# A change to a kernel

A Trainium2 kernel in raw Bass. Each change is traced through the code before it is run; then its result is given, and at the end why.

## The inputs

From the reference program:

~~~python
D_MODEL = 1024
BATCH = 1
SEQ = 512
DEPTH = 2
N_MIXERS = 2
N_ATTN_LAYERS = (DEPTH + 1) // 2
N_POOL_LAYERS = DEPTH // 2
N_HEADS = 8
HEAD_DIM = D_MODEL // (2 * N_HEADS)
V_DIM = 2 * HEAD_DIM
QK_WIDTH = 2 * N_HEADS * HEAD_DIM
ROT_DIM = HEAD_DIM // 4
ROPE_THETA = 500000.0
Q_BLOCK = 128
SUBLN_EPS = 1e-5
POOL_WINDOWS = (2, 4, 8, 16)
N_POOL_GROUPS = len(POOL_WINDOWS)
POOL_GROUP_DIM = D_MODEL // N_POOL_GROUPS
N_GROUPS = 4
EXPERTS_PER_GROUP = 8
N_EXPERTS = N_GROUPS * EXPERTS_PER_GROUP
TOP_K = 2
D_EXPERT = D_MODEL // 2
MOE_BLOCK = 128
ROUTER_BIAS_SCALE = 0.01
DEEPNORM_ALPHA = (2 * DEPTH) ** 0.25
DEEPNORM_BETA = (8 * DEPTH) ** -0.25
LN_EPS = 1e-5
DEPTH_2 = 1
CHUNK = 64
ATT_HEADS = 8
HEAD_DIM_2 = 64
ATT_WIDTH = ATT_HEADS * HEAD_DIM_2
LRU_WIDTH = D_MODEL - ATT_WIDTH
LRU_BLOCKS = 8
LRU_BLOCK_DIM = LRU_WIDTH // LRU_BLOCKS
CONV_WIDTH = 4
LRU_C = 8.0
TOP_K_INNER = 2
D_EXPERT_2 = 256
RMS_EPS = 1e-6
IN_COLS = sum(IN_SIZES)
def setup_inputs(seed=0):
    out = dict(first_inputs(seed))
    for name, value in second_inputs(seed + 1).items():
        if name != "x":
            out[name + "_2"] = value
    return out
def setup_inputs(seed=0):
    import zlib
    import numpy as np
    out = dict(_drawn_inputs(seed))
    spreads = {}
    factors = {'pool_scale': 3.202,
     'moe_b_grp_router': 6.057,
     'moe_b_exp_router': 3.154,
     'b_a_2': 8.0,
     'b_x_2': 8.0,
     'b_group_2': 8.0,
     'b_inner_2': 4.156}
    for name, (base, spread) in spreads.items():
        noise = np.random.default_rng([zlib.crc32(name.encode()), seed]).standard_normal(out[name].shape)
        drawn = base * np.exp(spread * noise) if base else spread * noise
        out[name] = __import__('jax').numpy.asarray(drawn.astype(out[name].dtype))
    for name, factor in factors.items():
        out[name] = (out[name] * factor).astype(out[name].dtype)
    return out
~~~

## The kernel

This version passes the check below. Parts that the changes do not touch are left out, as marked.

~~~python
import concourse.bass as bass
from concourse import mybir
from contextlib import ExitStack
D = 1024
S = 512
P = 128
T = S // P
K = D // P
E = 32
NG = 4
BLK = 64
MAIN = 64
# ... lines 13 to 24 left out
def weight_plan(w):
# ... lines 26 to 31 left out
    def rows(name, ap, width):
        for n in range(width // 512):
            for kk in range(2):
                add(name, ap[512 * kk:512 * kk + 512, 512 * n:512 * n + 512].rearrange("(k p) n -> p k n", p=P))
    rows("v", w["qkv"][:, 2 * D:3 * D], D)
    for pair in range(4):
        cols("qk", w["qkv"], 256 * pair)
        cols("qk", w["qkv"], D + 256 * pair)
    rows("wo", w["wo"], D)
# ... lines 41 to 45 left out
    rows("pout", w["pout"], D)
# ... lines 47 to 57 left out
    rows("out2", w["out2"], D)
    first["moe2"] = len(units)
    return units, first
def program(nc, t):
# ... lines 62 to 74 left out
    y_rows = nc.dram_tensor("y_rows", (rows_, D), f32, kind="Internal").ap()
    with ExitStack() as c:
# ... lines 77 to 83 left out
        h = sb("h", [P, T, D])
        hT = sb("hT", [P, K, S])
        ring = [sb(f"ring{i}", [P, UW]) for i in range(UNITS)]
        work = sb("work", [P, 18432])
# ... lines 88 to 92 left out
        bank = [c.enter_context(nc.psum_tensor(f"bank{i}", [P, 512], f32)) for i in range(8)]
        lnp = work[:, 16384:18432]
        def wk(lo, n, parts=(0, P)):
            return work[parts[0]:parts[1], lo:lo + n]
# ... lines 97 to 124 left out
        class Steps:
            def __init__(self, name, buffers, used, base, first_row):
                self.slot, self.sel = sem(f"{name}_slot"), sem(f"{name}_sel")
                self.xt, self.xT, self.sg = sem(f"{name}_xt"), sem(f"{name}_xT"), sem(f"{name}_sg")
                self.hg, self.ht, self.hT = sem(f"{name}_hg"), sem(f"{name}_ht"), sem(f"{name}_hT")
# ... lines 130 to 133 left out
            def at_mixture(self, l):
                self.n0, self.x0, self.sel0 = E * l, (E + 2) * l, (E // 2 + 2) * l
# ... lines 136 to 142 left out
        class Mixture:
            def __init__(self, l):
                self.l, self.F, self.base = l, FDIM[l], first[f"moe{l}"]
                self.upb = 6 if self.F == 512 else 3
                self.ov_units = sem(f"ov{l}_units")
                self.ov = Steps(f"ov{l}", 1, sem(f"ov{l}_used"), 1, E)
            def main(self):
# ... lines 150 to 153 left out
        steps = Steps("main", 2, units_used, 0, 0)
# ... lines 155 to 161 left out
                self.lam_in, self.lam_ex, self.var = sem("at_lam_in"), sem("at_lam_ex"), sem("at_var")
                self.std = sem("at_std")
                self.ckp, self.ck = sem("at_ckp"), sem("at_ck")
        class Pooling:
            def __init__(self):
                self.u, self.p, self.g = sem("po_u"), sem("po_p"), sem("po_g")
                self.y = sem("po_y")
        class Second:
            def __init__(self):
                self.copied, self.conv, self.pairs = sem("b2_copied"), sem("b2_conv"), sem("b2_pairs")
                self.sp_in, self.sp_e, self.decay = sem("b2_sp_in"), sem("b2_sp_e"), sem("b2_decay")
                self.tau, self.m2, self.mult = sem("b2_tau"), sem("b2_m2"), sem("b2_mult")
                self.free, self.f, self.f_in = sem("b2_free"), sem("b2_f"), sem("b2_f_in")
                self.f_e, self.c, self.lruT = sem("b2_f_e"), sem("b2_c"), sem("b2_lruT")
        par, at, po, b2 = Parameters(), Attention(), Pooling(), Second()
        ln3_done = sem("ln3_done")
        norm_var, norm_std = sem("norm_var"), sem("norm_std")
        def waits(eng, step_sem):
            count = [0]
            def link(ins):
                count[0] += 1
                ins.then_inc(step_sem, 1)
                eng.wait_ge(step_sem, count[0])
            return link
        def wait_unit(eng, u):
            eng.wait_ge(unit_loaded[u % UNITS], 16 * (u // UNITS + 1))
        t_units = [u for n in ("qk", "pin", "rec", "gate", "q2", "k2")
                   for u in range(first[n], first[n] + {"qk": 8, "pin": 4}.get(n, 2))]
        b_halves = [first[n] + 2 * i for n, k in (("v", 2), ("wo", 2), ("pout", 2), ("v2", 1), ("out2", 2))
                    for i in range(k)]
        def wait_half(eng, u, half):
            if half:
                eng.wait_ge(units_used, u + 1)
            else:
                eng.wait_ge(half_unit, t_units.index(u) + 1)
        def wait_tile(eng, u, tt):
            if tt == T - 1:
                eng.wait_ge(units_used, u + 2)
            else:
                eng.wait_ge(tile_done, 3 * b_halves.index(u) + tt + 1)
        def over_blocks(eng, body):
            for s in range(TURN):
                body(0, s)
            with eng.Fori(1, E // TURN) as i:
                for s in range(TURN):
                    body(i, s)
        sel = [wk(512 * i, 512).rearrange("p (t n) -> p t n", t=T) for i in range(2)]
        xgT = [wk(1024 + 1024 * i, 1024).rearrange("p (k n) -> p k n", k=K) for i in range(2)]
        pos = wk(7572, T * (E + 4)).rearrange("p (t n) -> p t n", t=T)
        rowA = wk(7716, T * E).rearrange("p (t n) -> p t n", t=T)
        oslot = wk(7844, T)
        sg, hg = wk(3072, 512, (BLK, P)), wk(3584, 512, (BLK, P))
        hgT = wk(4096, 256)
        ysb = [wk(4352 + 512 * i, 512) for i in range(2)]
        wr = wk(5376, 288).rearrange("p (k n) -> p k n", k=K)
        rbias = wk(5664, 36)
        logit = wk(5700, 144).rearrange("p (t n) -> p t n", t=T)
        gpad = wk(5844, 32).rearrange("p (t n) -> p t n", t=T)
        g8 = wk(5876, 32).rearrange("p (t n) -> p t n", t=T)
        e8 = wk(5908, 32).rearrange("p (t n) -> p t n", t=T)
        emask = wk(5940, 128).rearrange("p (t n) -> p t n", t=T)
        em = wk(6068, 128).rearrange("p (t n) -> p t n", t=T)
        hot1 = wk(6196, 128).rearrange("p (t n) -> p t n", t=T)
        hot2 = wk(6324, 128).rearrange("p (t n) -> p t n", t=T)
        hots = wk(6452, 128).rearrange("p (t n) -> p t n", t=T)
        rank = wk(6580, 128).rearrange("p (t n) -> p t n", t=T)
        rowE = wk(6708, 128).rearrange("p (t n) -> p t n", t=T)
        nblk, ovend, ovdiff, zero32 = (wk(6836 + 32 * i, 32) for i in range(4))
        ovcmp = wk(6964, 512).rearrange("p (j n) -> p j n", j=16)
        def over_tiles(v, n):
            return v.unsqueeze(1).to_broadcast([P, T, n])
        def over_last(v, n):
            return v.unsqueeze(2).to_broadcast([P, v.shape[1], n])
        ovf = wk(7476, 17)
        tokf = wk(7500, 64)
        wts = wk(7564, 8).rearrange("p (k t) -> p k t", k=2)
        ygat = [[wk(8192 + 2048 * i + 1024 * k, 1024) for k in range(2)] for i in range(T)]
        hn = wk(8192, 8192).rearrange("p (t d) -> p t d", t=T)[:, :, 0:D]
        rms0_gain = wk(1024, D)
        def dealt(v, k):
            return v.rearrange("p (k q) -> p q k", k=k)
        def as_dealt(v, k):
            return v.rearrange("p (q k) -> p q k", k=k)
        GU, DN, XT, HT, RT, CT = bank[0], bank[1], [bank[2], bank[6]], bank[3], bank[4], bank[5]
        v1 = wk(0, 4096).rearrange("p (t d) -> p t d", t=T)
        o1 = wk(4096, 4096).rearrange("p (t d) -> p t d", t=T)
        qT = [wk(8192 + 512 * i, 512) for i in range(4)]
        kT = [wk(10240 + 512 * i, 512) for i in range(4)]
        prob = [wk(12288 + 512 * i, 512) for i in range(2)]
        abuf = [wk(13312 + 512 * i, 512) for i in range(2)]
        aT = wk(14336, 512)
        raw = [wk(14848 + 512 * i, 512) for i in range(2)]
        rtmp = wk(15872, 512)
        ropec, ropes = wk(16384, 512), wk(16896, 512)
        subg = sm(0, 128)
        lamv = sm(128, 256).rearrange("p (a n) -> p a n", a=4)
        stats = sm(384, 12).rearrange("p (a n) -> p a n", a=2)
        mv = sm(396, 8).rearrange("p (t n) -> p t n", t=T)
        rstd = sm(404, 4)
        mx, negmax = sm(408, 2), sm(410, 2)
        rs, rr = sm(412, 2), sm(414, 2)
        lam = sm(416, 4)
        sumsq = sm(420, 32).rearrange("p (t n) -> p t n", t=T)
        orstd = sm(452, 32).rearrange("p (t n) -> p t n", t=T)
        rstd2 = sm(484, 4)
        ojunk = sb("ojunk", [P, P])[:, :]
        PAD = 16
        uT = wk(0, K * (S + PAD)).rearrange("p (k n) -> p k n", k=K)
        win = [wk(4224 + 1056 * i, 1056).rearrange("p (k n) -> p k n", k=2) for i in range(2)]
        pT = wk(6336, 4096).rearrange("p (k n) -> p k n", k=K)
        yT = wk(10432, 4096).rearrange("p (k n) -> p k n", k=K)
        pscale = sm(0, 8)
        def quad(lo):
            return wk(lo, 2048).rearrange("p (k n) -> p k n", k=4)
        bx, br, bi, bg, be = (quad(2048 * i) for i in range(5))
        q2T, k2T, v2 = quad(10240), quad(12288), quad(14336)
        fb = [wk(lo, 512, (0, 8)) for lo in (16384, 16896, 17920, 14336)]
        lg2, p2T = [wk(512 * i, 512) for i in range(3)], [wk(1536 + 512 * i, 512) for i in range(2)]
        p2, ckb = [wk(2560 + 512 * i, 512) for i in range(2)], [wk(3584 + 512 * i, 512) for i in range(2)]
        att2 = wk(4608, 2048).rearrange("p (t d) -> p t d", t=T)
        score2 = [bank[0], bank[1], bank[6]]
        negmax2 = sm(128, 3)
        wab = wk(17408, 512).rearrange("p (a c n) -> p a c n", a=2, c=4)
        convp = sm(0, 32)
        wf = sm(32, 64).rearrange("p (k n) -> p k n", k=K)
        bfg = sm(96, 1, (0, 8))
        spl = sm(100, 20)
        rs2, rr2 = sm(160, 4), sm(164, 4)
        taps = convp[:, 0:16].rearrange("p (w c) -> p w c", w=4)
        SERIES = 8
        R_REC, R_GATE, R_F, R_Q, R_LRU, R_K, R_V, R_END = 0, 4, 8, 9, 13, 21, 25, 29
        block = c.enter_context(nc.Block())
        @block.sync
        def _(sp):
            def load(u):
                if u >= UNITS:
                    sp.wait_ge(units_used, u - UNITS + 1)
                sp.dma_start(ring[u % UNITS][:, :], units[u]).then_inc(unit_loaded[u % UNITS], 16)
            def expert_units(m, l, e):
                gate, up, down = experts[l]
                if m.F == 512:
                    for kk in range(2):
                        for a in (gate, up):
                            yield a[e].rearrange("(p k) n -> p k n", p=P)[:, 4 * kk:4 * kk + 4, :]
                    for kk in range(2):
                        yield down[e].rearrange("(p k) n -> p k n", p=P)[:, 2 * kk:2 * kk + 2, :]
                else:
                    for a in (gate, up):
                        yield a[e].rearrange("(p k) n -> p k n", p=P)
                    yield down[e].rearrange("(p k) n -> p k n", p=P)
            def mixture(l):
                m = moe[l]
                def body(i, s):
                    for q, src in enumerate(expert_units(m, l, TURN * i + s)):
                        u = m.base + m.upb * s + q
                        sp.wait_ge(units_used, u - UNITS + 1 + TURN * m.upb * i)
# ... lines 318 to 361 left out
        def _(pe):
            def project_tokens(u, banks, half, th):
                v = ring[u % UNITS][:, :].rearrange("p (k n) -> p k n", k=K)
                for k in range(K):
                    mm = pe.matmul(banks[:, 256 * th:256 * th + 256], v[:, k, 128 * half:128 * half + 128],
                                   hT[:, k, 256 * th:256 * th + 256], start=(k == 0), stop=(k == K - 1))
                if th == 1:
                    mm.then_inc(units_used if half else half_unit, 1)
            def project_turned(name, src, u0):
                s = turns[name]
                def chunks(i0, th):
                    for i in range(i0, i0 + 2):
                        if th == 0:
                            wait_unit(pe, u0 + i)
                        for half in range(2):
                            project_tokens(u0 + i, bank[2 * i + half], half, th)
# ... lines 378 to 385 left out
            def project_t(u, banks, half, ks=range(K)):
                v = ring[u % UNITS][:, :].rearrange("p (k n) -> p k n", k=K)
                for k in ks:
                    mm = pe.matmul(banks[:, :], v[:, k, 128 * half:128 * half + 128], hT[:, k, :],
                                   start=(k == 0), stop=(k == K - 1))
                    if k == K - 1:
                        mm.then_inc(units_used if half else half_unit, 1)
            def project_b(u, operand, banks):
                for kk in range(2):
                    wait_unit(pe, u + kk)
                    v = ring[(u + kk) % UNITS][:, :].rearrange("p (k n) -> p k n", k=4)
                    for tt in range(T):
                        for k in range(4):
                            mm = pe.matmul(banks[tt][:, :], operand[:, 4 * kk + k, P * tt:P * tt + P], v[:, k, :],
                                           start=(kk + k == 0), stop=(kk + k == 4))
                        if tt == T - 1:
                            mm.then_inc(units_used, 1)
                        elif kk == 1:
                            mm.then_inc(tile_done, 1)
            def turn(name, src, chunks=K, tiles=range(T)):
                s = turns[name]
                for tt in tiles:
# ... lines 408 to 411 left out
                    for kk in range(chunks // 4):
                        for k in range(4):
                            mm = pe.transpose(bank[(2 * tt + kk) % 8][:, P * k:P * k + P],
                                              src[:, tt, P * (4 * kk + k):P * (4 * kk + k) + P], ident)
                        mm.then_inc(tiles_turned, 1)
            pe.wait_ge(const_loaded, 16)
            turn("x", h)
            pe.wait_ge(tiles_copied, turns["x"].copied_all)
            for n in range(2):
                project_b(first["v"] + 2 * n, hT, bank[4 * n:4 * n + 4])
            def chunk_unit(cc):
                pair, n = cc // 4, cc % 4
                return first["qk"] + 2 * pair + n // 2, n % 2
            def head_place(hh):
                return qT[hh % 4], kT[hh % 4]
            def scores(g):
                hh, qb = g // 4, g % 4
                if qb == 0:
                    pe.wait_ge(at.rope, 4 * (hh // 2) + 3 + hh % 2)
                q_, k_ = head_place(hh)
                for m in range(2):
                    rows = slice(64 * m, 64 * m + 64)
                    pe.matmul(bank[2 + 2 * (g % 2) + m][:, 0:P * (qb + 1)], q_[rows, P * qb:P * qb + P],
                              k_[rows, 0:P * (qb + 1)], start=True, stop=True).then_inc(at.sc, 1)
            def values(g):
                hh, qb = g // 4, g % 4
                pe.wait_ge(at.a, g + 1)
                for b in range(qb + 1):
                    mm = pe.transpose(bank[6][:, P * b:P * b + P], abuf[g % 2][:, P * b:P * b + P], ident)
                mm.then_inc(at.at, 1)
                pe.wait_ge(at.aT, g + 1)
                for b in range(qb + 1):
                    mm = pe.matmul(bank[7][:, 0:P], aT[:, P * b:P * b + P], v1[:, b, P * hh:P * hh + P],
                                   start=(b == 0), stop=(b == qb))
                mm.then_inc(at.av, 1)
            def permute(cc):
                pe.wait_ge(at.raw, cc + 1)
                pe.matmul(bank[cc % 2][:, :], rope_p, raw[cc % 2], start=True, stop=True).then_inc(at.perm, 1)
            pe.wait_ge(at.v, 2 * T)
            for step in range(5 * 8):
                pair, st = step // 8, step % 8
                if pair < 4:
                    cc = 4 * pair + st // 2
                    u, half = chunk_unit(cc)
                    if st % 2 == 0:
                        if cc >= 2:
                            pe.wait_ge(at.rope, cc - 1)
                        wait_unit(pe, u)
                    project_t(u, bank[cc % 2], half, range(4 * (st % 2), 4 * (st % 2) + 4))
                if pair >= 1:
                    scores(step - 8)
                if st % 2 == 0 and 1 <= 4 * pair + st // 2 <= 16:
                    permute(4 * pair + st // 2 - 1)
                if step > 8:
                    values(step - 9)
            values(31)
            turn("o1", o1)
            pe.wait_ge(tiles_copied, turns["o1"].copied_all)
            for n in range(2):
                project_b(first["wo"] + 2 * n, hT, bank[4 * n:4 * n + 4])
            turn("mix0", hn)
            def mixture(l, before, src):
                m = moe[l]
                main = m.main()
                F, half_f = m.F, m.F // 128
                pe.wait_ge(tiles_copied, turns[before].copied_all)
                pe.wait_ge(routing.router_loaded, 64 * l + (64 if l < 2 else 112))
                for tt in range(T):
                    for k in range(K):
                        mm = pe.matmul(RT[:, 36 * tt:36 * tt + 36], hT[:, k, P * tt:P * tt + P], wr[:, k, :],
                                       start=(k == 0), stop=(k == K - 1))
                mm.then_inc(routing.logits, 1)
                pe.wait_ge(routing.onehots, l + 1)
                for tt in range(T):
                    for t0 in range(tt + 1):
                        mm = pe.matmul(CT[:, 32 * tt:32 * tt + 32], tri if t0 == tt else ones, hots[:, t0, :],
                                       start=(t0 == 0), stop=(t0 == tt))
                for t0 in range(T):
                    mm = pe.matmul(CT[:, 128:160], ones, hots[:, t0, :], start=(t0 == 0), stop=(t0 == T - 1))
                mm.then_inc(routing.ranks, 1)
                def turn_block(k, out, rows, eye):
# ... lines 493 to 505 stand in the diff
                        for kk in range(2):
                            need(2 * kk)
                            need(2 * kk + 1)
                            for k in range(4):
                                for a in range(2):
                                    v = unit(2 * kk + a).rearrange("p (k n) -> p k n", k=4)
                                    mm = pe.matmul(GU[BLK * a:BLK * a + BLK, :], xT_[:, 4 * kk + k, :], v[:, k, :],
                                                   start=(kk + k == 0), stop=(kk + k == 4))
                            mm.then_inc(b.used, 2)
                    else:
                        need(0)
                        need(1)
                        for k in range(K):
                            for a in range(2):
                                v = unit(a).rearrange("p (k n) -> p k n", k=K)
                                mm = pe.matmul(GU[BLK * a:BLK * a + BLK, 0:F], xT_[:, k, :], v[:, k, :],
# ... lines 522 to 532 stand in the diff
                        need(m.upb - F // 256 + kk)
                        v = unit(m.upb - F // 256 + kk).rearrange("p (k n) -> p k n", k=2)
                        for k in range(2):
                            for n in range(2):
                                mm = pe.matmul(DN[BLK * n:BLK * n + BLK, :], hT_[:, 2 * kk + k, :],
                                               v[:, k, 512 * n:512 * n + 512],
                                               start=(kk + k == 0), stop=(2 * kk + k == half_f - 1))
                        mm.then_inc(b.used, 1)
                pe.wait_ge(main.sel, main.sel0 + 1)
                turn_rows(main, 0, 0, P)
                turn_rows(main, 0, 1, P)
                def body(i, s):
                    pair, of_pair = s // 2, s % 2
                    def unit(q):
                        return ring[(m.base + m.upb * s + q) % UNITS][:, :]
# ... lines 548 to 557 stand in the diff
                pe.wait_ge(routing.indices, m.l + 1)
                count = pe.value_load(ovi[0:1, 16:17], min_val=0, max_val=OVF)
                with pe.If(count > 0):
                    with pe.Fori(0, count) as j:
                        pe.wait_ge(m.ov.sel, j + 1)
                        turn_rows(m.ov, 0, 0, BLK)
                        turn_rows(m.ov, 0, 1, BLK)
                        expert(m.ov, j, xgT[0][:, :, 0:BLK], 2 * j + 2, lambda q: ring[(m.base + q) % UNITS][:, :],
                               lambda q: pe.wait_ge(m.ov_units, 16 * m.upb * j + 16 * m.upb), None)
            mixture(0, "mix0", hn)
            project_turned("ffn0", h, first["pin"])
            u = first["pgrp"]
            wait_unit(pe, u)
            v = ring[u % UNITS][:, :].rearrange("p (k n) -> p k n", k=K)
            for g in range(4):
                pe.wait_ge(po.p, g + 1)
                for half in range(2):
                    for k in range(2):
                        mm = pe.matmul(bank[2 * g + half][:, :], v[:, 2 * g + k, P * half:P * half + P],
                                       pT[:, 2 * g + k, :], start=(k == 0), stop=(k == 1))
                    if g < 3 or half == 0:
                        mm.then_inc(po.g, 1)
            mm.then_inc(units_used, 1)
            pe.wait_ge(po.y, K)
            for n in range(2):
                project_b(first["pout"] + 2 * n, yT, bank[4 * n:4 * n + 4])
            turn("mix1", hn)
            mixture(1, "mix1", hn)
            project_turned("rms0", hn, first["rec"])
            def bank_of(r):
                if r >= 8:
                    pe.wait_ge(b2.copied, r - 7)
                return bank[r % 8]
            def results(name, r):
                for u in range(first[name], first[name] + 2):
                    wait_unit(pe, u)
                    for half in range(2):
                        project_t(u, bank_of(r), half)
                        r += 1
            pe.wait_ge(par.wf, 16)
            bk = bank_of(R_F)
            for k in range(K):
                mm = pe.matmul(bk[0:8, :], wf[:, k, :], hT[:, k, :], start=(k == 0), stop=(k == K - 1))
            mm.then_inc(b2.f, 1)
            results("q2", R_Q)
            pe.wait_ge(par.wab, 64)
            for ch in range(4):
                pe.wait_ge(b2.conv, ch + 1)
                for a in range(2):
                    bk = bank_of(R_LRU + 2 * ch + a)
                    for b in range(2):
                        half = slice(64 * b, 64 * b + 64)
                        mm = pe.matmul(bk[half, :], wab[half, a, ch, :], bx[half, ch, :], start=True, stop=True)
                    mm.then_inc(b2.pairs, 1)
            results("k2", R_K)
            pe.wait_ge(b2.copied, R_V - 8 + 4)
            project_b(first["v2"], hT, [bank[(R_V + tt) % 8] for tt in range(T)])
            pe.wait_ge(b2.copied, R_END)
            pe.wait_ge(b2.c, 1)
            def spread_c(hh):
                if hh >= 1:
                    pe.wait_ge(at.ck, hh)
                pe.matmul(bank[7][:, :], ident[0:8, hh:hh + 1].to_broadcast([8, P]), fb[0],
                          start=True, stop=True).then_inc(at.ckp, 1)
            def scores2(g):
                hh, qb = g // 4, g % 4
                half = slice(64 * (hh % 2), 64 * (hh % 2) + 64)
                if g >= 3:
                    pe.wait_ge(at.negmax, 64 + g - 2)
                pe.matmul(score2[g % 3][:, 0:P * (qb + 1)], q2T[half, hh // 2, P * qb:P * qb + P],
                          k2T[half, hh // 2, 0:P * (qb + 1)], start=True, stop=True).then_inc(at.sc, 1)
            def turn_p2(g):
                qb = g % 4
                pe.wait_ge(at.exp, 64 + g + 1)
                for b in range(qb + 1):
                    mm = pe.transpose(bank[2 + g % 2][:, P * b:P * b + P], p2[g % 2][:, P * b:P * b + P], ident)
                mm.then_inc(at.at, 1)
            def values2(g):
# ... lines 636 to 639 left out
                for b in range(qb + 1):
                    mm = pe.matmul(bank[4 + g % 2][:, 0:64], p2T[g % 2][:, P * b:P * b + P],
                                   v2[:, b, 64 * hh:64 * hh + 64], start=(b == 0), stop=(b == qb))
                mm.then_inc(at.av, 1)
# ... lines 644 to 658 left out
            for n in range(2):
                project_b(first["out2"] + 2 * n, hT, bank[4 * n:4 * n + 4])
# ... lines 661 to 663 left out
        def _(act):
            def turned(name, chunks=K, tiles=range(T)):
                s = turns[name]
                for tt in tiles:
                    for kk in range(chunks // 4):
                        n = chunks // 4 * tt + kk + 1
                        act.wait_ge(tiles_turned, s.copied0 + n)
                        act.activation(hT[:, 4 * kk:4 * kk + 4, P * tt:P * tt + P],
# ... lines 672 to 699 left out
            for step in range(5 * 8 + 1):
# ... lines 701 to 712 left out
                if step < 32 and step % 2:
                    cc = step // 2
                    pair, n = cc // 4, cc % 4
                    wait_half(act, first["qk"] + 2 * pair + n // 2, n % 2)
# ... lines 717 to 722 left out
            def mixture(l):
                m = moe[l]
                main = m.main()
                F = m.F
# ... lines 727 to 732 left out
                def expert(b, j, s, reuse):
                    act.wait_ge(b.used, b.base + m.upb * j + m.upb - F // 256)
                    act.activation(sg[:, 0:F], GU[0:BLK, 0:F], ACT.Silu).then_inc(b.sg, 1)
                    act.wait_ge(b.used, b.base + m.upb * j + m.upb)
                    if reuse is not None:
                        act.wait_ge(b.y_stored[s], b.store0[s] + reuse)
                    act.activation(ysb[s], DN[:, :], ACT.Copy).then_inc(b.ysb, 1)
                    act.wait_ge(b.ysb, b.n0 + j + 1)
# ... lines 741 to 744 left out
                def body(i, s):
                    first_turn = type(i) is int
                    reuse = None if first_turn and s < 2 and l == 0 else 32 * (s // 2) + 16 * TURN * i
                    expert(main, TURN * i + s, s % 2, reuse)
# ... lines 749 to 751 left out
                with act.If(count > 0):
                    for s in range(2):
                        act.wait_ge(main.y_stored[s], main.store0[s] + 32 * E // 2)
# ... lines 755 to 852 left out
        def _(dve):
# ... lines 854 to 859 left out
            def layer_norm(which, done, count0):
# ... lines 861 to 868 left out
                for tt in range(T):
                    link(dve.tensor_scalar(h[:, tt, :], h[:, tt, :], mv[:, tt, 0:1], rstd[:, tt:tt + 1],
                                           ALU.subtract, ALU.mult))
                    link(dve.tensor_tensor(h[:, tt, :], h[:, tt, :], lnp[:, 0:D], ALU.mult))
                    dve.tensor_tensor(dealt(hn[:, tt, :], K), as_dealt(h[:, tt, :], K), as_dealt(lnp[:, D:2 * D], K),
                                      ALU.add).then_inc(done, 1)
                dve.wait_ge(done, count0 + T)
            def rms_norm(gain, par_sem, dst, done, count0, eps):
# ... lines 877 to 880 left out
                link(dve.tensor_scalar(rstd, rstd, 1.0 / D, eps, ALU.mult, ALU.add))
# ... lines 882 to 903 left out
            def tile_normal(tt, which, done, count0):
# ... lines 905 to 907 left out
                link(dve.scalar_tensor_tensor(out=h[:, tt, :], in0=h[:, tt, :], scalar=mv[:, tt, 0:1], in1=lnp[:, 0:D],
                                              op0=ALU.subtract, op1=ALU.mult))
                dve.scalar_tensor_tensor(out=h[:, tt, :], in0=h[:, tt, :], scalar=rstd[:, tt:tt + 1],
                                         in1=lnp[:, D:2 * D], op0=ALU.mult, op1=ALU.add).then_inc(done, 1)
                dve.wait_ge(done, count0 + tt + 1)
            def tile_square(tt, dst):
# ... lines 914 to 918 left out
                dve.tensor_scalar(r, r, 1.0 / D, 1e-6, ALU.mult, ALU.add).then_inc(norm_var, 1)
# ... lines 920 to 946 left out
            def rope(cc):
                dve.wait_ge(at.perm, cc + 1)
                pair, n = cc // 4, cc % 4
                dst = (qT if n < 2 else kT)[(2 * pair + n % 2) % 4]
# ... lines 951 to 991 left out
            def mixture(l):
                m = moe[l]
                main = m.main()
                F = m.F
# ... lines 996 to 1012 left out
                link(dve.tensor_tensor(emask, over_tiles(con[:, C_GRP:C_GRP + E], E), over_last(tokf[:, 60:64], E),
                                       ALU.is_equal))
                link(dve.tensor_tensor(em, logit[:, :, NG:NG + E], emask, ALU.mult))
                link(dve.tensor_scalar(emask, emask, BIG, -BIG, ALU.mult, ALU.add))
                link(dve.tensor_tensor(em, em, emask, ALU.add))
                best(em, e8, T)
                dve.tensor_copy(tokf[:, 52:56], top8[:, T:2 * T, 0])
                link(dve.tensor_copy(tokf[:, 56:60], top8[:, T:2 * T, 1]))
                expert_row = over_tiles(con[:, C_IO:C_IO + E], E)
                dve.tensor_tensor(hot1, expert_row, over_last(tokf[:, 52:56], E), ALU.is_equal)
                link(dve.tensor_tensor(hot2, expert_row, over_last(tokf[:, 56:60], E), ALU.is_equal))
                dve.tensor_tensor(hots, hot1, hot2, ALU.add).then_inc(routing.onehots, 1)
                dve.tensor_tensor(tokf[:, 0:16].rearrange("p (t n) -> p t n", t=T), gpad[:, :, 0:NG],
                                  over_last(g8[:, :, 0], NG), ALU.subtract)
                link(dve.tensor_tensor(tokf[:, 16:20], e8[:, :, 1], e8[:, :, 0], ALU.subtract))
                dve.sem_inc(routing.exp_in, 1)
                dve.wait_ge(routing.onehots, l + 1)
                dve.wait_ge(routing.ranks, l + 1)
                dve.tensor_copy(ovdiff, CT[:, 128:160])
                link(dve.tensor_copy(rank, CT[:, 0:128].rearrange("p (t n) -> p t n", t=T)))
                link(dve.scalar_tensor_tensor(out=rowE, in0=rank, scalar=float(MAIN), in1=hots,
                                              op0=ALU.is_lt, op1=ALU.mult))
                link(dve.scalar_tensor_tensor(out=rowE, in0=rank, scalar=1.0, in1=rowE, op0=ALU.add, op1=ALU.mult))
                link(dve.tensor_scalar(pos[:, :, 0:E], rowE, -1.0, None, ALU.add))
                slots = over_tiles(con[:, C_SLOT:C_SLOT + BLK], BLK)
                def select(buf, e):
                    for n in range(2):
                        ins = dve.tensor_tensor(sel[buf][:, :, BLK * n:BLK * n + BLK], slots,
                                                pos[:, :, bass.ds(e + n, 1)].to_broadcast([P, T, BLK]), ALU.is_equal)
                    ins.then_inc(main.sel, 1)
                def copy_rows(b, buf, half, count, width):
                    dve.wait_ge(b.xt, b.x0 + count)
                    dve.tensor_copy(xgT[buf][:, 4 * half:4 * half + 4, 0:width],
                                    XT[half][:, :].rearrange("p (k n) -> p k n", k=4)[:, :, 0:width])\
                        .then_inc(b.xT, 1)
                select(0, 0)
                select(1, 2)
                copy_rows(main, 0, 0, 1, P)
                copy_rows(main, 0, 1, 2, P)
                nth = len(rank_thresholds())
                over = ovcmp[:, 0:nth, :]
                link(dve.tensor_tensor(over, ovdiff.unsqueeze(1).to_broadcast([P, nth, E]),
                                       over_last(con[:, C_TH:C_TH + nth], E), ALU.is_gt))
                link(dve.tensor_reduce(nblk, over.rearrange("p k n -> p n k"), AX, ALU.add))
                link(dve.tensor_tensor_scan(ovend, nblk, zero32, 0.0, ALU.add, ALU.add))
                link(dve.tensor_tensor(ovdiff, ovend, nblk, ALU.subtract))
                link(dve.tensor_scalar(ovdiff, ovdiff, float(BLK), float(E * BLK - MAIN), ALU.mult, ALU.add))
                link(dve.scalar_tensor_tensor(out=ovdiff, in0=con[:, C_IO:C_IO + E], scalar=-float(BLK), in1=ovdiff,
                                              op0=ALU.mult, op1=ALU.add))
                link(dve.scalar_tensor_tensor(out=rowE, in0=rank, scalar=float(MAIN), in1=over_tiles(ovdiff, E),
                                              op0=ALU.is_ge, op1=ALU.mult))
                link(dve.tensor_tensor(rowE, rowE, rank, ALU.add))
                link(dve.scalar_tensor_tensor(out=rowE, in0=expert_row, scalar=float(BLK), in1=rowE,
                                              op0=ALU.mult, op1=ALU.add))
                dve.tensor_tensor(hot1, hot1, rowE, ALU.mult)
                dve.tensor_tensor(hot2, hot2, rowE, ALU.mult)
                link(dve.scalar_tensor_tensor(out=rowA, in0=rowE, scalar=1.0, in1=hots, op0=ALU.add, op1=ALU.mult))
                dve.tensor_reduce(tokf[:, 44:48], hot1, AX, ALU.add)
                dve.tensor_reduce(tokf[:, 48:52], hot2, AX, ALU.add)
                link(dve.tensor_scalar(rowA, rowA, -1.0, None, ALU.add))
                dve.tensor_copy(idx[:, :], tokf[:, 44:52])
                link(dve.tensor_tensor(ovcmp[:, 0:OVF, :], ovend.unsqueeze(1).to_broadcast([P, OVF, E]),
                                       over_last(con[:, C_J:C_J + OVF], E), ALU.is_le))
                link(dve.tensor_reduce(ovf[:, 0:OVF], ovcmp[:, 0:OVF, :], AX, ALU.add))
                link(dve.tensor_scalar(ovf[:, 0:OVF], ovf[:, 0:OVF], float(E - 1), None, ALU.min))
                dve.tensor_copy(ovi[:, 0:OVF], ovf[:, 0:OVF])
                dve.tensor_copy(ovi[:, 16:17], ovend[:, E - 1:E]).then_inc(routing.indices, 1)
                dve.wait_ge(routing.exp_out, l + 1)
                dve.tensor_reduce(tokf[:, 40:44], tokf[:, 20:36].rearrange("p (t n) -> p t n", t=T), AX, ALU.add)
                link(dve.tensor_scalar(tokf[:, 16:20], tokf[:, 36:40], 1.0, None, ALU.add))
                link(dve.tensor_tensor(tokf[:, 40:44], tokf[:, 40:44], tokf[:, 16:20], ALU.mult))
                link(dve.reciprocal(wts[:, 0, :], tokf[:, 40:44]))
                link(dve.tensor_tensor(wts[:, 1, :], wts[:, 0, :], tokf[:, 36:40], ALU.mult))
                def expert(b, j, ahead):
# ... lines 1087 to 1096 stand in the diff
                    if s % 2:
                        select(pair % 2, j + 3)
                over_blocks(dve, body)
                dve.wait_ge(routing.indices, m.l + 1)
                count = dve.value_load(ovi[0:1, 16:17], min_val=0, max_val=OVF)
                with dve.If(count > 0):
                    with dve.Fori(0, count) as j:
                        e = dve.value_load(ovi[0:1, bass.ds(j, 1)], min_val=0, max_val=E - 1)
                        dve.tensor_scalar(oslot, rowA[:, :, bass.ds(e, 1)], con[:, bass.ds(C_OB + j, 1)], None,
                                          ALU.subtract).then_inc(m.ov.slot, 1)
                        dve.wait_ge(m.ov.slot, j + 1)
                        dve.tensor_tensor(sel[0][:, :, 0:BLK], slots, over_last(oslot, BLK), ALU.is_equal)\
                            .then_inc(m.ov.sel, 1)
                        copy_rows(m.ov, 0, 0, 2 * j + 1, BLK)
                        copy_rows(m.ov, 0, 1, 2 * j + 2, BLK)
                        expert(m.ov, j, None)
            mixture(0)
            for tt in range(T + 1):
                if tt < T:
                    combine_tile(0, tt)
                    tile_variance(tt)
                if tt >= 1:
                    tile_normal(tt - 1, par.ln1, tiles_written, turns["ffn0"].src0)
            link(dve.memset(uT[:, :, 0:PAD], 0.0))
            for i in range(2):
                link(dve.memset(win[i][:, :, 0:PAD], 0.0))
            for g in range(4):
                dve.wait_ge(po.u, 2 * g + 2)
                src = uT[:, 2 * g:2 * g + 2, :]
                width = 1
                for d in range(g + 1):
                    dst = win[d % 2]
                    link(dve.tensor_tensor(dst[:, :, PAD:], src[:, :, PAD:], src[:, :, PAD - width:PAD + S - width],
                                           ALU.add))
                    src, width = dst, 2 * width
                pg = pT[:, 2 * g:2 * g + 2, :]
                u_ = uT[:, 2 * g:2 * g + 2, PAD:]
                link(dve.scalar_tensor_tensor(out=pg, in0=src[:, :, PAD:], scalar=1.0 / width, in1=u_,
                                              op0=ALU.mult, op1=ALU.subtract))
                for k in range(2):
                    link(dve.tensor_tensor(pg[:, k, 0:PAD], src[:, k, PAD:2 * PAD],
                                           con[:, C_INV + PAD * g:C_INV + PAD * g + PAD], ALU.mult))
                    link(dve.tensor_tensor(pg[:, k, 0:PAD], pg[:, k, 0:PAD], u_[:, k, 0:PAD], ALU.subtract))
                dve.sem_inc(po.p, 1)
            residual(first["pout"], ALPHA)
            layer_norm(par.ln2, tiles_written, turns["mix1"].src0)
            mixture(1)
            for tt in range(T + 2):
                if tt < T:
                    combine_tile(1, tt)
                    tile_variance(tt)
                if 1 <= tt <= T:
                    tile_normal(tt - 1, par.ln3, ln3_done, 0)
                    tile_square(tt - 1, hn)
                if tt >= 2:
                    tile_rms(tt - 2, rms0_gain, par.rms0, hn, tiles_written)
            dve.wait_ge(tiles_written, turns["rms0"].src_all)
            def log1p(y, w, acc):
                link(dve.tensor_scalar(w, y, 2.0, None, ALU.add))
                link(dve.reciprocal(w, w))
                link(dve.tensor_tensor(y, y, w, ALU.mult))
                link(dve.tensor_tensor(w, y, y, ALU.mult))
                link(dve.tensor_scalar(acc, w, 1.0 / (2 * SERIES + 1), None, ALU.mult))
                for n in range(SERIES - 1, -1, -1):
                    link(dve.scalar_tensor_tensor(out=acc, in0=acc, scalar=1.0 / (2 * n + 1), in1=w if n else y,
                                                  op0=ALU.add, op1=ALU.mult))
            dve.wait_ge(par.conv, 128)
            lm, sy, sw, sacc, sp8 = convp[:, 28:32], spl[:, 0:4], spl[:, 4:8], spl[:, 8:12], spl[:, 12:16]
            link(dve.scalar_tensor_tensor(out=sy, in0=lm, scalar=-1.0, in1=lm, op0=ALU.mult, op1=ALU.min))
            dve.sem_inc(b2.sp_in, 1)
            dve.wait_ge(b2.sp_e, 1)
            log1p(sy, sw, sacc)
            link(dve.tensor_scalar(sp8, lm, -1.0, 0.0, ALU.mult, ALU.max))
            link(dve.scalar_tensor_tensor(out=sp8, in0=sacc, scalar=2.0, in1=sp8, op0=ALU.mult, op1=ALU.add))
# ... lines 1171 to 1207 left out
            for ch in range(4):
                dve.tensor_tensor(hT[:, 4 + ch, :], bx[:, ch, :], bg[:, ch, :], ALU.mult).then_inc(b2.lruT, 1)
# ... lines 1210 to 1239 left out
            rms_norm(lnp[:, 0:D], par.rms1, hn, tiles_written, turns["rms1"].src0, 1e-6)
            mixture(2)
            for tt in range(T + 1):
# ... lines 1243 to 1245 left out
                if tt >= 1:
                    tile_rms(tt - 1, lnp[:, D:2 * D], par.rms2, hn, out_ready)
        @block.gpsimd
        def _(pool):
# ... lines 1250 to 1254 left out
            def load_norm(s, layer, half, after, count):
                pool.wait_ge(after, count)
                bcast(lnp[:, 0:D], t["ln_g"][layer, half:half + 1, :], s, D)
                bcast(lnp[:, D:2 * D], t["ln_b"][layer, half:half + 1, :], s, D)
            load_norm(par.ln0, 0, 0, at.rope, 16)
            def mixture(l, before):
                m = moe[l]
                main = m.main()
# ... lines 1263 to 1278 left out
                for s in range(2):
                    pool.wait_ge(main.y_stored[s], main.store0[s] + 32 * E // 2)
# ... lines 1281 to 1296 left out
            bcast(rms0_gain, t["mix_norm_2"], par.rms0, D)
# ... lines 1298 to 1316 left out
            bcast(lnp[:, 0:D], t["ffn_norm_2"], par.rms1, D)
            bcast(lnp[:, D:2 * D], t["final_norm_2"].unsqueeze(0), par.rms2, D)
# ... lines 1319 to 1354 left out
def kernel(**inputs):
# ... lines 1356 to 1366 left out
    aps["out"] = nc.dram_tensor("out_0_dram", (1, S, D), _mybir.dt.float32, kind="ExternalOutput").ap()
# ... lines 1368 to 1370 left out
~~~

## The check

Each version is built for the chip and then run in the instruction-level simulator with its race detector on. The run must end, and the outputs must be finite and agree with the reference within bounds. A version can fail by a data race, a semaphore race, a deadlock, NaN or inf, wrong values, a read of memory that it has not written, or a refusal by the build. The simulator fills memory that was never written with NaN and refuses most reads of bytes that still belong to an earlier tile.

## Change 1, to the kernel above

~~~diff
--- before.py
+++ after.py
@@ -493,13 +493,14 @@
                     if k == 0:
                         return pe.matmul(out, rows, eye, start=True, stop=True)
                     return pe.transpose(out, rows, eye)
-                def turn_rows(b, buf, half, width):
-                    for k in range(4):
+                def turn_rows(b, buf, half, width, ks=range(4)):
+                    for k in ks:
                         for tt in range(T):
                             c0 = P * (4 * half + k)
                             mm = pe.matmul(XT[half][:, P * k:P * k + width], src[:, tt, c0:c0 + P],
                                            sel[buf][:, tt, 0:width], start=(tt == 0), stop=(tt == T - 1))
-                    mm.then_inc(b.xt, 1)
+                    if ks[-1] == 3:
+                        mm.then_inc(b.xt, 1)
                 def expert(b, j, xT_, turned_, unit, need, ahead):
                     pe.wait_ge(b.xT, b.x0 + turned_)
                     if F == 512:
@@ -522,11 +523,13 @@
                                                start=(k == 0), stop=(k == K - 1))
                         mm.then_inc(b.used, 2)
                     if ahead is not None:
-                        ahead()
+                        ahead(range(3))
                     pe.wait_ge(b.hg, b.n0 + j + 1)
                     for k in range(half_f):
                         mm = turn_block(k, HT[:, BLK * k:BLK * k + BLK], hg[:, P * k:P * k + P], ident[BLK:P, BLK:P])
                     mm.then_inc(b.ht, 1)
+                    if ahead is not None:
+                        ahead(range(3, 4))
                     pe.wait_ge(b.hT, b.n0 + j + 1)
                     hT_ = hgT.rearrange("p (k n) -> p k n", k=4)
                     for kk in range(F // 256):
@@ -548,10 +551,10 @@
                     def need(q):
                         u = m.base + m.upb * s + q
                         pe.wait_ge(unit_loaded[u % UNITS], 16 * (u // UNITS + 1) + 16 * (TURN * m.upb // UNITS) * i)
-                    def ahead():
-                        if of_pair == 0:
+                    def ahead(ks):
+                        if of_pair == 0 and ks[0] == 0:
                             pe.wait_ge(main.sel, main.sel0 + TURN // 2 * i + pair + 2)
-                        turn_rows(main, (pair + 1) % 2, of_pair, P)
+                        turn_rows(main, (pair + 1) % 2, of_pair, P, ks)
                     expert(main, TURN * i + s, xgT[pair % 2][:, :, BLK * of_pair:BLK * of_pair + BLK],
                            TURN * i + 2 * pair + 2, unit, need, ahead)
                 over_blocks(pe, body)
@@ -1087,10 +1090,10 @@
                     dve.wait_ge(b.sg, b.n0 + j + 1)
                     dve.tensor_tensor(dealt(hg[:, 0:F], F // P), as_dealt(sg[:, 0:F], F // P),
                                       as_dealt(GU[BLK:P, 0:F], F // P), ALU.mult).then_inc(b.hg, 1)
+                    dve.wait_ge(b.ht, b.n0 + j + 1)
+                    dve.tensor_copy(hgT[:, 0:F // 2], HT[:, 0:F // 2]).then_inc(b.hT, 1)
                     if ahead is not None:
                         ahead()
-                    dve.wait_ge(b.ht, b.n0 + j + 1)
-                    dve.tensor_copy(hgT[:, 0:F // 2], HT[:, 0:F // 2]).then_inc(b.hT, 1)
                 def body(i, s):
                     pair, j = s // 2, TURN * i + s
                     expert(main, j, lambda: copy_rows(main, (pair + 1) % 2, s % 2, j + 3, P))
~~~

### Trace

1. Hunks.
   - PE `turn_rows` gains `ks=range(4)` and increments `b.xt` only when `ks[-1] == 3`. It touches `XT` (banks 2 and 6), `sel` and `src`.
   - PE `expert` now calls `ahead(range(3))` before the `b.hg` wait and `ahead(range(3, 4))` after `b.ht`. `HT` is bank 3.
   - PE `ahead(ks)` waits on `main.sel` only when `ks[0] == 0`.
   - DVE `expert` moves the `b.ht` wait and the `hgT` copy (incrementing `b.hT`) in front of `ahead()`, which is `copy_rows`: wait `b.xt`, write `xgT`, increment `b.xT`.

2. Counts of `xt`. The first calls `turn_rows(main, 0, 0, P)` and `turn_rows(main, 0, 1, P)` use the default `ks`, so `ks[-1]` is 3 and they give 1 and 2. In expert j, `range(3)[-1]` is 2, so no increment; `range(3, 4)[-1]` is 3, so one increment. Expert 0 gives 3, expert 15 gives 18, expert 31 gives 34. DVE waits for `x0 + j + 3`: 3, 18, 34. `ks` is a static Python range, also inside the `Fori`, and `mm` is always bound. The overflow calls use the default. The counts agree.

3. Can PE and DVE block each other? PE in expert j: GU, XT k=0..2, wait `hg`, HT, increment `ht`, XT k=3, increment `xt`, wait `hT`, DN. DVE: wait `sg`, increment `hg`, wait `ht`, increment `hT`, wait `xt`, increment `xT`. `xt` needs nothing after `ht`, and `hT` needs no `xt`. ACT's `sg` waits only on the GU part of `b.used` and its own earlier work. For the next pair, PE waits `main.sel0 + TURN // 2 * i + pair + 2`: pair 0 wants 2 (the two initial selects), pair 1 wants 3, raised by the `select` after expert 1, whose `xt` PE has already issued. No cycle forms.

4. Is `XT[half]` overwritten before its last copy is read? Expert j writes `XT[j % 2]`, last read by the copy in expert j-2, which raises `xT` to j+1. PE waits at the head of expert j for `TURN * i + 2 * pair + 2`: j+2 for even j, j+1 for odd j. Expert 2 waits 4 and needs 3; expert 3 waits 4 and needs 4; expert 31 waits 32 and needs 32. This wait precedes `ahead(range(3))`, so the direct semaphore closes the question without help from `hT`.

5. Bank conflicts. While PE does XT k=3, DVE may copy `HT`: bank 2 or 6 against bank 3. While DVE copies `XT[0]` in expert j even, PE may go on to DN (bank 1), GU (bank 0) and, in expert j+1, `XT[1]` (bank 6). GU of j+1 comes after PE's `hg` wait of j, and `hg` follows `sg`, so both readers of bank 0 are finished. HT of j+1 comes after PE's `hT` wait of j. The two halves never share a bank.

6. Accumulation. Each k in XT opens its group with `start=(tt == 0)` and closes it at tt=3 before the next k. The PSUM page of the Trainium skill says a starting matmul clears written-bits, not data, over its own bank and quadrants. HT matmuls between k=2 and k=3 hit bank 3, and k=3 clears only bits of finished groups. Data of k=0..2 survive. Operands and shapes are unchanged.

7. Do `xgT`, `sel` and `hgT` survive inside the loop? Copy j writes `xgT[(pair + 1) % 2]`, last read by the previous pair's GU matmuls; DVE has passed `sg` of j, which follows GU of j on PE, and matmuls complete in program order. `hgT` of j-1 is read by DN of j-1, also before GU of j. `select` after an odd expert writes `sel[pair % 2]`, read in pair-1 by XT work that ended before an `xt` DVE has waited for. All are ordered.

8. Tail of the loop. Expert 31 is pair 15, s odd: its copy writes `xgT[(15 + 1) % 2]` = `xgT[0]`, chunks 4..7, raising `xT` to 34. The last PE wait is for 32, so nobody on PE waits for 33 or 34. Before the change, this copy stood on the DVE queue ahead of the `hgT` copy that raises `hT`, so `hT` of expert 31 covered it: PE's DN, ACT's `ysb` and the y store all followed. Now `hT` is raised first. DN 31, `ysb` and the store can complete without the copy. Who relied on that?

9. Later PE users of banks 2 and 6. Overflow `turn_rows` waits `m.ov.sel`, raised by a later DVE instruction; the PSUM page states that the VectorE queue is strict FIFO. The next `turn` takes tiles from later DVE norms (`tiles_written`). Its wait lines are left out, but the tiles it must read are made after the copy.

10. Later users of `xgT[0]`, which is work columns 1024 to 2048. `rms0_gain = wk(1024, D)` covers exactly those 1024 columns. Pool fills it with `bcast(rms0_gain, t["mix_norm_2"], par.rms0, D)` after mixture 1. The printed waits in Pool's `mixture` before it are `pool.wait_ge(main.y_stored[s], main.store0[s] + 32 * E // 2)`. In the old order the chain was: copy 31, `hT`, DN, `ysb`, `y_stored`, Pool, DMA. In the new order copy 31 (columns 1536 to 2048) hangs off `xt` and raises only `xT`, beside that chain. `y_stored` no longer implies it.

11. Can another printed wait restore the order? `routing.indices` is raised before the expert loop. With overflow blocks, DVE runs more instructions after copy 31, and an overflow store would imply the copy; Pool's waits for overflow stores are in lines left out, and the block count depends on data. DVE's later norms follow the copy in the queue, but no printed Pool wait before this `bcast` names one. Lines 1281 to 1296 are left out and might hold such a wait. `bcast` takes no wait argument, unlike `load_norm`, which takes `after`.

12. Other mixtures. After mixture 0, `uT` at work column 0 is written by DVE and, through the later projection, after DVE's norms; `load_norm` touches only `lnp` at 16384. For the norm after mixture 2, `par.rms2` goes to `lnp`. `ygat` starts at 8192. So only the `rms0_gain` load meets the moved copy.

13. Weighing. The loop itself holds: counts, banks and deadlock all close. The one lost edge is `copy_rows` of expert 31 in mixture 1 against the DMA that fills `rms0_gain`, both writing work columns 1536 to 2048. In practice the copy would be finished long before the DMA, so values would likely stay right, but nothing printed orders the two and a race detector judges order. The forecast is a data race, with doubt for the unseen Pool lines and for an overflow that would order the pair.

Verdict before the run: it fails with a data race (chance of passing: 27 in 100).

### Result

The version failed with a data race.

~~~text
RaceCondition: Single-core race (core 0)
WRITE(work) without proper synchronization with prior op WRITE(work) which is DVE instruction #941, but this WRITE is only synchronized with DVE instructions through #940. The current op is SDMA packets on SWDGE queue 0 (qPoolDynamic) engines 0,1,2,3,4,5,6,7,8,9,10,11,12,13,14,15 (#38 on engine 0).
Prior Instruction I-7517 : DVE TensorCopy wait:S[main_xt]>=R[DVE_tmp_7514] out=[dt.float32@work_set+1536:[[18432, 128], [1, 512]]] in=[dt.float32@bank6_set:[[512, 128], [1, 512]]]  update:S[main_xT]++1
Current Instruction I-8704 :  PL DMACopy out=[dt.float32@work_set+1024:[[18432, 128], [1, 1024]]] in=[dt.float32@in_mix_norm_2_dram_set:[[0, 128], [1, 1024]]] queue=qPoolDynamic mode=Copy oob_is_err=True cce_op=AluOpType.bypass single_packet=False ant_dge_precooked=False  update:S[par_rms0]+=16
~~~

## Trying a fix

Step 10 found this: DVE #941 is `copy_rows` of expert 31 in mixture 1, from `bank6`, and the `par_rms0` load is ordered only through #940, the moved `hgT` copy. Pool needs `main_xT` at `2 * (E + 2)`, 68, where the load begins.

~~~diff
--- before.py
+++ after.py
@@ -1298,4 +1298,5 @@
             load_norm(par.ln3, 1, 1, tiles_written, turns["mix1"].src_all)
             mixture(1, "mix1")
+            pool.wait_ge(steps.xT, 2 * (E + 2))
             bcast(rms0_gain, t["mix_norm_2"], par.rms0, D)
             pool.wait_ge(ln3_done, T)
~~~

Each mixture raises `main_xT` 34 times, so 68 is reached only by the named copy, and overflow uses its own semaphore. Increments of mixture 2 follow the counted ones on DVE. The copy needs only PE's `xt`, never the load, so Pool should not deadlock. Later writes of these columns follow DVE norms, hence follow the copy. The remaining risk is a hidden user in left-out lines; a pass is likely. Chance of passing: 92 in 100.

The patched version passed the check.

The run confirms that the added wait removes the reported race and that no other fault shows in the simulator; the patched version was not run on a chip. It cures the fault with one direct edge from copy to load. The reorder stays; only the load's freedom to start before that copy goes. "#940, the moved `hgT` copy" is an inference: the message does not name #940's instruction. The forecast's "Later writes of these columns follow DVE norms" rests partly on left-out lines.

## Why change 1 failed

The rule, from the message: a DMA's write must be synchronized with DVE's prior write to the same bytes. Before the change, the copy preceded the `hT` increment on the DVE queue, so Pool's wait on `y_stored` covered it without naming it.

On a chip nothing printed orders the pair either. A late copy would spoil half the gain, yet the copy needs only `xt`, raised before DN, so it would likely finish first; not run.

The trace in hindsight. The forecast was right, and by the true cause. Step 8 decided it ("DN 31, `ysb` and the store can complete without the copy"), and step 10 matched the columns to `rms0_gain`.

Step 8's "pair 15" rests on `TURN`, which is left out: `pair` is `s // 2` inside a turn, so 15 is the global pair. The parity it needs is settled by the message's +1536 and bank 6.

Steps 11 and 13 left a doubt over Pool's unprinted waits and an overflow that might restore the order; the result settles that neither did in this run. Step 12 found no other load exposed, resting partly on left-out lines; the run of the patched version reports none.

To carry over. When a read or a write is moved behind the semaphore increment that used to follow it on its queue, trace it, in the last loop trip too, to every later conflicting use of those bytes whose order relied on that increment, including DMA loads under another name. Another chain of waits that covers the moved access is enough.
